# A change to a kernel

A Trainium2 kernel in Tile. Each change is traced through the code before it is run; then its result is given, and at the end why.

## The inputs

From the reference program:

~~~python
D_MODEL = 1024
BATCH = 1
SEQ = 1024
DEPTH = 1
DEC_BATCH = 8
DEC_SEQ = 4
PAST_LEN = 4096
PAGE_SIZE = 128
HEAD_DIM = 64
N_HEADS_A = 8
N_KV_A = 2
WINDOW_A = 128
B_PAIRS = ((128, 1), (512, 4), (2048, 16))
N_GROUPS_B = 3
HEADS_PER_GROUP_B = 4
POOL_WINDOWS = (2, 4, 8, 16)
POOL_GROUP_WIDTH = 64
POOL_STATE = 15
WIDTH_A = N_HEADS_A * HEAD_DIM
WIDTH_B = HEADS_PER_GROUP_B * HEAD_DIM
WIDTH_C = len(POOL_WINDOWS) * POOL_GROUP_WIDTH
PROJ_SIZES = (WIDTH_A, N_KV_A * HEAD_DIM, N_KV_A * HEAD_DIM, WIDTH_A,
              N_GROUPS_B * WIDTH_B, N_GROUPS_B * WIDTH_B, N_GROUPS_B * WIDTH_B, WIDTH_B,
              WIDTH_C, WIDTH_C, 3 * D_MODEL)
D_IN = 2 * WIDTH_A + 2 * N_KV_A * HEAD_DIM + 3 * N_GROUPS_B * WIDTH_B + WIDTH_B + 2 * WIDTH_C + 3 * D_MODEL
BLOCK = 128
RMS_EPS = 1e-6
NEG_INF = -1e30
kernel_name = 'hybrid_gated_swa_dilated_pool_step'
_drawn_inputs = setup_inputs
def setup_inputs(seed: int = 0) -> dict:
    key = jax.random.key(seed)
    ks = jax.random.split(key, 17)
    def nrm(k, shape, scale):
        return jax.random.normal(k, shape, jnp.float32) * scale
    kv_b = [(DEPTH, DEC_BATCH, 2, w, HEADS_PER_GROUP_B, HEAD_DIM) for (w, _) in B_PAIRS]
    return {
        'x_prompt': nrm(ks[0], (BATCH, SEQ, D_MODEL), 1.0),
        'x_sample': nrm(ks[1], (DEC_BATCH, DEC_SEQ, D_MODEL), 1.0),
        'state_a': nrm(ks[2], (DEPTH, DEC_BATCH, 2, WINDOW_A, N_KV_A, HEAD_DIM), 1.0),
        'state_b1': nrm(ks[3], kv_b[0], 1.0),
        'state_b2': nrm(ks[4], kv_b[1], 1.0),
        'state_b3': nrm(ks[5], kv_b[2], 1.0),
        'state_c': nrm(ks[6], (DEPTH, DEC_BATCH, POOL_STATE, WIDTH_C), 1.0),
        'norm_w': 1.0 + nrm(ks[7], (DEPTH, D_MODEL), 0.1),
        'final_norm_w': 1.0 + nrm(ks[8], (D_MODEL,), 0.1),
        'w_in': nrm(ks[9], (DEPTH, D_MODEL, D_IN), D_MODEL ** -0.5),
        'sink_a': nrm(ks[10], (DEPTH, N_HEADS_A), 0.5),
        'w_proj_a': nrm(ks[11], (DEPTH, WIDTH_A, D_MODEL), WIDTH_A ** -0.5),
        'w_proj_b': nrm(ks[12], (DEPTH, WIDTH_B, D_MODEL), WIDTH_B ** -0.5),
        'w_proj_c': nrm(ks[13], (DEPTH, WIDTH_C, D_MODEL), WIDTH_C ** -0.5),
        'w_pool': nrm(ks[14], (DEPTH, len(POOL_WINDOWS), POOL_GROUP_WIDTH, POOL_GROUP_WIDTH), POOL_GROUP_WIDTH ** -0.5),
        'pool_scale': 1.0 + nrm(ks[15], (DEPTH, WIDTH_C), 0.1),
        'w_out': nrm(ks[16], (DEPTH, D_MODEL, D_MODEL), 0.5 * D_MODEL ** -0.5),
    }
def setup_inputs(seed=0):
    import zlib
    import numpy as np
    out = dict(_drawn_inputs(seed))
    spreads = {}
    factors = {'sink_a': 8.0, 'pool_scale': 4.471}
    for name, (base, spread) in spreads.items():
        noise = np.random.default_rng([zlib.crc32(name.encode()), seed]).standard_normal(out[name].shape)
        drawn = base * np.exp(spread * noise) if base else spread * noise
        out[name] = jnp.asarray(drawn.astype(out[name].dtype))
    for name, factor in factors.items():
        out[name] = (out[name] * factor).astype(out[name].dtype)
    return out
~~~

## The kernel

This version passes the check below. Parts that the changes do not touch are left out, as marked.

~~~python
import numpy as np
import concourse.bass as bass
import concourse.tile as tile
from concourse import mybir
from concourse.masks import make_identity
F32 = mybir.dt.float32
F32R = mybir.dt.float32r
AF = mybir.ActivationFunctionType
ALU = mybir.AluOpType
PSUM = bass.MemoryType.PSUM
DRAM = bass.MemoryType.DRAM
D = 1024
L = 1024
NS = 32
NT = L + NS
CH = ((0, 384), (384, 384), (768, 288))
DIL = (1, 4, 16)
WIN = (128, 512, 2048)
EPS = 1e-6
BIG = 1e30
N_IN = 58
N_TILES = 66
def slopes(n):
    return np.float32(2.0) ** (np.float32(-8.0) * (np.arange(n, dtype=np.float32) + np.float32(1.0)) / np.float32(n))
SL_A = slopes(8)
SL_B = slopes(12)
def slope_of(pair, hd):
    if pair < 4:
        return float(SL_A[pair + 4 * hd])
    g, p = divmod(pair - 4, 2)
    return float(np.float32(SL_B[4 * g + 2 * p + hd]) * np.float32(DIL[g]))
# ... lines 32 to 34 left out
    def table(dist, ok):
        return np.where(ok, dist, BIG).astype(np.float32)
# ... lines 37 to 68 left out
def build(tc, x_p, x_s, w_in, w_pr, w_out, nw, fnw, sink, sinkrow, w_pool, pscale, st_a, st_b1, st_b2, st_b3, st_c,
# ... lines 70 to 72 left out
    pe, act, dve, pool, sp = nc.tensor, nc.scalar, nc.vector, nc.gpsimd, nc.sync
    st_b = (st_b1, st_b2, st_b3)
    o_bp = (b1_p, b2_p, b3_p)
    o_bs = (b1_s, b2_s, b3_s)
    def open_pool(name, bufs=1, **kw):
        cm = tc.tile_pool(name=name, bufs=bufs, **kw)
        return cm, cm.__enter__()
    def close(cm):
        cm.__exit__(None, None, None)
    psum_cm, psum = open_pool("psum", 2, space=PSUM)
    dram_cm, dram = open_pool("dram", 1, space=DRAM)
    const_cm, const = open_pool("const")
    xt_cm, xtp = open_pool("xt")
    wr_cm, wr = open_pool("wr")
    def bank(tag):
        return psum.tile([128, 512], F32, tag=tag, name=f"ps_{tag}")
# ... lines 89 to 97 left out
    def w_load(n):
        if n >= len(seq) or n in raws:
            return
        kind, i = seq[n]
        raw = wr.tile([128, 8, 128], F32, tag="raw", name="w_raw", bufs=1)
        (sp if n == 0 else act).dma_start(out=raw, in_=(w_in if kind == "in" else w_pr)[i])
        raws[n] = raw
    def w_split(n):
        if n >= len(seq) or n in splits:
            return
        w_load(n)
        raw = raws[n]
        if seq[n][0] == "in":
            hi = wr.tile([128, 8, 128], F32R, tag="whi", name="w_hi", bufs=2)
            lo = wr.tile([128, 8, 128], F32R, tag="wlo", name="w_lo", bufs=2)
            act.activation(out=hi, in_=raw, func=AF.Copy)
            dve.tensor_tensor(out=lo, in0=raw, in1=hi.bitcast(F32), op=ALU.subtract)
        else:
            hi = wp_pool[0].tile([128, 8, 128], F32R, tag="phi", name="p_hi")
            lo = wp_pool[0].tile([128, 8, 128], F32R, tag="plo", name="p_lo")
            act.activation(out=hi, in_=raw, func=AF.Copy, scale=0.25)
            dve.scalar_tensor_tensor(out=lo, in0=raw, scalar=0.25, in1=hi.bitcast(F32), op0=ALU.mult, op1=ALU.subtract)
        splits[n] = (hi, lo)
    wp_pool = [None]
    copies = []
    for n in range(8):
        for kv in range(2):
# ... lines 125 to 128 left out
        for kv in range(2):
# ... lines 130 to 133 left out
    def state_copy(k=1):
        for _ in range(k):
            if not copies:
                return
            dst, src = copies.pop()
            rows, cols = src.shape
            parts = 16
            sp.dma_start(out=dst.rearrange("r c -> (r c)").rearrange("(a b) -> a b", a=parts),
                         in_=src.rearrange("r c -> (r c)").rearrange("(a b) -> a b", a=parts))
    side = []
    def pump(k=1):
        for _ in range(k):
            while side:
                try:
                    next(side[0])
                    break
                except StopIteration:
                    side.pop(0)
            else:
                return
    waiting = []
    credit = [0.0]
    def later(ticks, fn):
        waiting.append([ticks, fn])
    def tick(rate):
        for w in waiting:
            w[0] -= 1
        while waiting and waiting[0][0] <= 0:
            waiting.pop(0)[1]()
        credit[0] += rate
        while credit[0] >= 1.0:
            credit[0] -= 1.0
            pump()
    def settle():
        while waiting:
            waiting.pop(0)[1]()
    def drain():
        settle()
        while side:
            pump()
    ident = const.tile([128, 128], F32, name="ident")
    make_identity(nc, ident)
    mhalf = const.tile([128, 1], F32, name="mhalf")
    pool.memset(mhalf, -0.5)
    sink_sb = const.tile([128, 8], F32, name="sink_sb")
    nsink = const.tile([128, 8], F32, name="nsink")
    sinkrow_sb = const.tile([128, 2], F32, name="sinkrow_sb")
    nsinkrow = const.tile([128, 2], F32, name="nsinkrow")
    pw_sb = const.tile([128, 2, 17], F32, name="pw_sb")
    psc_sb = const.tile([128, 2], F32, name="psc_sb")
    nm_a = const.tile([128, 64], F32, name="nm_a")
    z_a = const.tile([128, 64], F32, name="z_a")
    nm_b = [const.tile([128, 32], F32, name=f"nm_b{g}") for g in range(3)]
    z_b = [const.tile([128, 32], F32, name=f"z_b{g}") for g in range(3)]
    qsmp = const.tile([128, 10, 32], F32, name="qsmp")
    ksmp = const.tile([128, 7, 32], F32, name="ksmp")
    vnat = const.tile([32, 7, 128], F32, tag="reuse", name="vnat")
    usmp = const.tile([128, 2, 32], F32, name="usmp")
    osmp = const.tile([128, 6, 32], F32, name="osmp")
    o_scr = [dram.tile([128, 1024], F32, name=f"o_scr{p}") for p in range(10)]
    rz_scr = dram.tile([64, 128], F32, name="rz_scr")
    st_scr = [dram.tile([4, 8, 128], F32, name=f"st_scr{i}") for i in range(2)]
    w_scr = dram.tile([3, 32, 128], F32, name="w_scr")
    xh = xtp.tile([128, 8, NT], F32R, tag="xh", name="xh")
    xl = xtp.tile([128, 8, NT], F32R, tag="xl", name="xl")
    gc1_cm, gc1 = open_pool("gc1")
    up = [gc1.tile([128, 16 + NT], F32, tag=f"c{t}", name=f"up{t}") for t in range(2)]
    at_cm, at0 = open_pool("attn")
    nwb = at0.tile([128, D], F32, tag="bias", name="nwb", bufs=2)
    act.dma_start(out=nwb, in_=bass.AP(tensor=nw.tensor, offset=nw.offset, ap=[[0, 128], [1, D]]))
    def x_tile(i):
        rows = 128 if i < 8 else NS
        xt = at0.tile([128, D], F32, tag=f"q{i % 2}", name="x_nat", bufs=2)
        sp.dma_start(out=xt[:rows], in_=x_p[i * 128:(i + 1) * 128, :] if i < 8 else x_s)
        return xt
    def x_scale(i):
        rows = 128 if i < 8 else NS
        xt = xtiles.pop(i)
        sq = [at0.tile([128, 512], F32, tag="e", name="sq", bufs=4) for _ in range(2)]
        junk = at0.tile([128, D], mybir.dt.bfloat16, tag="pt", name="junk", bufs=3)
        ss = at0.tile([128, 2], F32, tag="ss", name="ss", bufs=3)
# ... lines 215 to 221 left out
    def x_turn(i):
        rows = 128 if i < 8 else NS
        sq = xscaled.pop(i)
        c0 = i * 128
        for half in range(2):
            ps = bank("t" if half else "s")
            v = ps.rearrange("p (k t) -> p k t", k=4)[:, :, :rows]
            for k in range(4):
                pe.transpose(ps[:, k * 128:k * 128 + rows], sq[half][:rows, k * 128:(k + 1) * 128], ident[:rows, :rows])
            h = xh[:, 4 * half:4 * half + 4, c0:c0 + rows]
            act.activation(out=h, in_=v, func=AF.Copy)
            dve.tensor_tensor(out=xl[:, 4 * half:4 * half + 4, c0:c0 + rows], in0=v, in1=h.bitcast(F32), op=ALU.subtract)
    xtiles, xscaled = {}, {}
    def proj_chunk(n, c0, cn, tag="pj"):
        hi, lo = splits[n]
        ps = bank(tag)
        step = 0
        for k in range(8):
            for a, b in ((hi, xh), (hi, xl), (lo, xh)):
                pe.matmul(ps[:, :cn], lhsT=a[:, k, :], rhs=b[:, k, c0:c0 + cn], start=(step == 0), stop=(step == 23))
                step += 1
            if k % 2 == 1:
                yield None
        yield ps
    def run_chunk(n, c0, cn, evac, rate):
        for ps in proj_chunk(n, c0, cn):
            if ps is None:
                tick(rate)
            else:
                evac(c0, cn, ps)
    def project(n, evac, rate=1.0, ncopy=2):
        w_split(n)
        w_split(n + 1)
        later(3, lambda: w_load(n + 2))
        state_copy(ncopy)
        for c0, cn in CH:
            run_chunk(n, c0, cn, evac, rate)
    def attn_pool():
        return at[0]
    at = [None]
    qt, kt, vt, bias_t = {}, {}, {}, {}
    def perm_dst(t, c0, n):
        u0, nu = c0 // 8, n // 8
        return t[:, :, u0:u0 + nu]
    def perm_src(v):
        return v.rearrange("p (u r) -> p r u", r=8)
    def evac_q(pair):
        tiles = [at[0].tile([128, 8, 128], F32R, tag=f"q{hd}", name=f"q{hd}", bufs=2) for hd in range(2)]
# ... lines 270 to 287 left out
    def kv_index(pair):
        return 0 if pair < 4 else pair - 3
    def out_cols(pair):
        p = (pair - 4) % 2
        return slice(128 * p, 128 * p + 128) if pair >= 4 else slice(0, 128)
    def evac_k(pair):
        k1 = [at[0].tile([128, 8, 128], F32R, tag=f"k1{hd}", name=f"k1{hd}", bufs=2) for hd in range(2)]
        k2 = [at[0].tile([128, 8, 128], F32R, tag=f"k2{hd}", name=f"k2{hd}", bufs=2) for hd in range(2)]
# ... lines 296 to 298 left out
        first = {-1: 896, 0: 896, 1: 512, 2: 0}[g]
        win = 128 if g < 0 else WIN[g]
        dst_t = a_p if g < 0 else o_bp[g]
        def evac(c0, cn, ps):
# ... lines 303 to 323 left out
            if lo_t < c0 + n:
                m = c0 + n - lo_t
                kst = at[0].tile([128, 384], F32, tag="kst", name="kst", bufs=2)
                act.activation(out=kst[:, :m], in_=ps[:, lo_t - c0:n], func=AF.Copy)
                def rows_out():
                    tp = bank("t")
                    for t in range(m // 128):
                        pe.transpose(tp[:, t * 128:(t + 1) * 128], kst[:, t * 128:(t + 1) * 128], ident)
                    ko = at[0].tile([128, 3, 128], F32, tag="ko", name="ko", bufs=2)
                    dve.tensor_copy(out=ko.rearrange("p t c -> p (t c)")[:, :m], in_=tp[:, :m])
                    r0 = win - L + lo_t
                    sp.dma_start(out=dst_t[0, r0:r0 + m, out_cols(pair)].rearrange("(t p) c -> p t c", p=128), in_=ko[:, :m // 128, :])
                later(4, rows_out)
        return evac
    def evac_v(pair):
        v = at[0].tile([128, 8, 128], F32, tag="v", name="v", bufs=3)
        vst = at[0].tile([128, 8, 128], F32, tag="vst", name="vst", bufs=1)
# ... lines 341 to 345 left out
        def evac(c0, cn, ps):
# ... lines 347 to 353 left out
            vs = at[0].tile([128, 32], F32, tag="vs", name="vs", bufs=2)
            act.activation(out=vs, in_=ps[:, n:n + NS], func=AF.Copy)
            def half_out(half):
                tp = bank("t")
                for t in range(4):
                    pe.transpose(tp[:, t * 128:(t + 1) * 128], vst[:, 4 * half + t, :], ident)
                act.activation(out=v[:, 4 * half:4 * half + 4, :].rearrange("p s c -> p (s c)"), in_=tp, func=AF.Copy)
            def sample_out():
                tp = bank("t")
                pe.transpose(tp[:32, :128], vs, ident)
                act.activation(out=vnat[:, vi, :], in_=tp[:32, :128], func=AF.Copy)
                oc = out_cols(pair)
                if g < 1:
                    sp.dma_start(out=dst_t[1, :, oc], in_=v[:, 7, :])
                else:
                    u0 = 64 if g == 1 else 0
                    r0 = 0 if g == 1 else 1024
                    dst = dst_t[1, r0:r0 + 8 * (128 - u0), oc].rearrange("(u r) c -> u r c", r=8)
                    sp.dma_start(out=dst, in_=v[u0:128, :, :])
# ... lines 373 to 376 left out
    def make_bias(pair):
        g = -1 if pair < 4 else (pair - 4) // 2
        nb = 2 if g == 1 else 1
        t = at[0].tile([128, 2, 2, 256], F32, tag="bias", name="bias", bufs=2)
        for hd in range(2):
# ... lines 382 to 390 left out
    def geometry(pair, b):
        g = -1 if pair < 4 else (pair - 4) // 2
        if g <= 0:
            if b == 0:
                return 0, 0, 128, 0, 128, [0]
            return 128 * (b - 1), 0, 256, 0, 0, [b - 1, b]
        if g == 1:
            h, c = divmod(b, 4)
            return 0, 0, 256, h, 0, [c, c + 4]
        c, h = divmod(b, 2)
        return 256 * c, 128 * h, 128, 0, 0, [b]
    e_t, pt_t, o_ps = {}, {}, {}
    def stats(pair, hd, b):
        if pair < 4:
            col = (2 * pair + hd) * 8 + b
            return nm_a[:, col:col + 1], z_a[:, col:col + 1]
        g, p = divmod(pair - 4, 2)
        col = (2 * p + hd) * 8 + b
        return nm_b[g][:, col:col + 1], z_b[g][:, col:col + 1]
    def emit_s(pair, b):
        key0, off, nk, h, boff, _ = geometry(pair, b)
        far = 6 <= pair < 8
        k1, k2 = kt[pair if pair >= 4 else 0]
        ps = bank("s")
        e = at[0].tile([128, 2, 256], F32, tag="e", name="e", bufs=4)
        for hd in range(2):
# ... lines 417 to 423 left out
        for hd in range(2):
# ... lines 425 to 432 left out
    def emit_t(pair, b):
# ... lines 434 to 437 left out
        for hd in range(2):
# ... lines 439 to 441 left out
        pt = at[0].tile([128, 512], F32, tag="pt", name="pt", bufs=3)
# ... lines 443 to 449 left out
    def emit_pv(pair, b):
        tiles = geometry(pair, b)[5]
# ... lines 452 to 456 left out
        ps = o_ps[0]
        c0 = (b % 4) * 128
# ... lines 459 to 463 left out
        if b % 4 == 3:
            half = b // 4
            os_ = at[0].tile([128, 512], F32, tag="os", name="os", bufs=2)
# ... lines 467 to 504 left out
    def flush_attention(pair):
        while done["o"] < 8 * (pair + 1):
            tick(1.0)
    def stats_a():
        t = at[0].tile([128, 64], F32, tag="sta", name="sta")
        dve.tensor_tensor(out=t.rearrange("p (i h b) -> p i h b", h=2, b=8), in0=nm_a.rearrange("p (i h b) -> p i h b", h=2, b=8),
                          in1=sink_sb.rearrange("p (h i) -> p i h", h=2).unsqueeze(3).to_broadcast([128, 4, 2, 8]), op=ALU.add)
        act.activation(out=t, in_=t, func=AF.Exp)
        dve.tensor_tensor(out=t, in0=t, in1=z_a, op=ALU.add)
        dve.reciprocal(out=t, in_=t)
        tp = bank("t")
        pe.transpose(tp[:64, :128], t, ident)
        r = at[0].tile([64, 128], F32, tag="str", name="str")
        dve.tensor_copy(out=r, in_=tp[:64, :128])
        sp.dma_start(out=rz_scr, in_=r)
    def stats_b1():
        for i, src in enumerate((nm_b[0], z_b[0])):
            tp = bank("t")
            pe.transpose(tp[:32, :128], src, ident)
            r = at[0].tile([64, 128], F32, tag="str", name="str")
            dve.tensor_copy(out=r[:32].rearrange("p (r u) -> p r u", r=8), in_=tp[:32, :128].rearrange("p (u r) -> p r u", r=8))
            for hd in range(4):
                sp.dma_start(out=st_scr[i][hd].rearrange("s (b u) -> b s u", u=16),
                             in_=r[8 * hd:8 * hd + 8].rearrange("b (s u) -> b s u", u=16))
    def stats_b(pl):
        nmr = pl.tile([32, 3, 128], F32, name="nmr")
        zr = pl.tile([32, 3, 128], F32, name="zr")
        tmp = pl.tile([32, 3, 128], F32, name="tmpr")
        for i, (dst, src) in enumerate(((nmr, nm_b), (zr, z_b))):
# ... lines 534 to 550 left out
        sp.dma_start(out=w_scr.rearrange("g r u -> r g u"), in_=nmr)
    def sample(pl):
        sb = pl.tile([128, 5, 160], F32, name="sb")
        sp.dma_start(out=sb, in_=c_sb.rearrange("p (t k) -> p t k", t=5))
        near = []
        def load_near(src):
            t = pl.tile([128, 8, 128], F32, tag="near", name="near", bufs=2)
            sp.dma_start(out=t, in_=src)
            near.append(t)
        load_near(kt_a)
        load_near(kt_b1[:, 0])
        qn = pl.tile([128, 10, 2, 32], F32, name="qn")
# ... lines 563 to 567 left out
        qm = pl.tile([128, 6, 2, 128], F32, tag="near_p", name="qm")
# ... lines 569 to 574 left out
        qd = [pl.tile([128, 2, 2, 512], F32, tag="diag", name="qd") for g in range(1)]
        st = pl.tile([128, 40], F32, name="sst")
        es = [pl.tile([128, 160], F32, name=f"es{t}") for t in range(5)]
        kv_tiles = {}
        def load_kv(what, g, nq):
            for half in range(2):
                n = 4 * half + nq
                t = pl.tile([128, 16 + L], F32, tag="kv", name="kv", bufs=5)[:, :1024]
                if what == "k":
                    sp.dma_start(out=t, in_=(kt_b2 if g == 1 else kt_b3)[n])
                else:
                    src = st_b[g][n, 1]
                    step = DIL[g]
                    v = src.rearrange("(j r) c -> j (r c)", r=step)[:, 0:4 * 256]
                    sp.dma_start(out=t, in_=v)
                kv_tiles[what, g, n] = t
# ... lines 591 to 593 left out
        def load_ahead(i):
            while nxt[0] < len(loads) and nxt[0] <= i:
                load_kv(*loads[nxt[0]])
                nxt[0] += 1
# ... lines 598 to 660 left out
        pm_all = pl.tile([128, 2, 2, 2, 128], F32, tag="near_p", name="pm")
        pm = [pm_all[:, t] for t in range(2)]
        pool.memset(pm_all, 0.0)
        pd = pl.tile([128, 2, 2, 512], F32, tag="diag", name="pd")
        pool.memset(pd, 0.0)
        pn = [None] * 5
        def probs(t):
# ... lines 668 to 671 left out
            pn[t] = pl.tile([32, 4, 32], F32, tag="pn", name="pn", bufs=2)
# ... lines 673 to 683 left out
        def pv_new(ps, t, start, stop):
            for half in range(2):
                for p in range(2):
                    r0 = 64 * p + 32 * half
                    vi = 0 if t < 2 else 2 * t - 3 + p
                    pe.matmul(ps[r0:r0 + 32, 0:128], lhsT=pn[t][:, 2 * p + half, :], rhs=vnat[:, vi, :], start=start, stop=stop)
        def finish(ps, o0):
            ot = pl.tile([128, 128], F32, tag="ot", name="ot", bufs=2)
            act.activation(out=ot, in_=ps[:, 0:128], func=AF.Copy)
            yield
            yield
            tp = bank("t")
            pe.transpose(tp[:, 0:128], ot, ident)
            for hh in range(2):
                hs = slice(64 * hh, 64 * hh + 64)
                dve.tensor_copy(out=osmp[hs, o0:o0 + 2, :].rearrange("p a (b t) -> p a b t", b=2),
                                in_=tp[hs, 0:128].rearrange("p (a b c) -> p a b c", a=2, b=2)[:, :, :, 16 * hh:16 * hh + 16])
        def pv_near(ps, t, start, stop):
            pv_new(ps, t, start, False)
            for nq in range(4):
                for half in range(2):
                    n = 4 * half + nq
                    for p in range(2):
                        r0 = 64 * p + 32 * half
                        rhs = near[3 if t < 2 else 4 + p][:, n, :]
                        pe.matmul(ps[r0:r0 + 32, 0:128], lhsT=pm[t % 2][:, p, half, 32 * nq:32 * nq + 32], rhs=rhs,
                                  start=False, stop=(stop and nq == 3))
                yield
# ... lines 712 to 721 left out
        ps = bank("o")
# ... lines 723 to 741 left out
        kn = pl.tile([32, 7, 128], F32, tag="kv", name="kn", bufs=5)
        for half in range(2):
            tp = bank("t")
            m = 4 if half == 0 else 3
            for i in range(m):
                pe.transpose(tp[:32, 128 * i:128 * i + 128], ksmp[:, 4 * half + i, :], ident)
            dve.tensor_copy(out=kn[:, 4 * half:4 * half + m, :].rearrange("p a c -> p (a c)"), in_=tp[:32, :128 * m])
            yield
        for kv, src in ((0, kn), (1, vnat)):
            for n in range(8):
                rows = slice(4 * n, 4 * n + 4)
                sp.dma_start(out=a_s[n, kv, 124:128, :], in_=src[rows, 0, :])
                for g in range(3):
                    w = WIN[g]
                    sp.dma_start(out=o_bs[g][n, kv, w - 4:w, :].rearrange("i (p c) -> i p c", p=2), in_=src[rows, 1 + 2 * g:3 + 2 * g, :])
            yield
    def pooling(pl, up, oc):
        wpl = [pl.tile([128, 128], F32, name=f"wpl{t}") for t in range(2)]
        diff = oc
        sa = pl.tile([128, 16 + L], F32, tag="kv", name="pool_sa", bufs=5)
        sbb = pl.tile([128, 16 + L], F32, tag="kv", name="pool_sb", bufs=5)
        for t in range(2):
            pool.memset(wpl[t], 0.0)
            for hh in range(2):
                hs = slice(64 * hh, 64 * hh + 64)
                sp.dma_start(out=wpl[t][hs, 64 * hh:64 * hh + 64], in_=w_pool[2 * t + hh])
        ext = pl.tile([128, 2, 8, 20], F32, name="ext")
        ea = pl.tile([128, 8, 20], F32, name="ext_a")
        eb = pl.tile([128, 8, 20], F32, name="ext_b")
        pool.memset(ext, 0.0)
        sp.dma_start(out=ext[:, :, :, 1:16], in_=ct)
        for t in range(2):
            dve.tensor_copy(out=ext[:, t, :, 16:20], in_=usmp[:, t, :].rearrange("p (n i) -> p n i", i=4))
        for t in range(2):
            u = up[t]
            n = 16 + L
            def window(dst, src, sh, base, upto, hs=slice(0, 128), eng=dve):
                eng.tensor_tensor(out=dst[hs, base:upto], in0=src[hs, base:upto], in1=src[hs, base - sh:upto - sh], op=ALU.add)
            if t == 0:
# ... lines 781 to 796 left out
            e = ext[:, t]
            def win_s(dst, src, sh, base, hs=slice(0, 128)):
                dve.tensor_tensor(out=dst[hs, :, base:20], in0=src[hs, :, base:20], in1=src[hs, :, base - sh:20 - sh], op=ALU.add)
            win_s(ea, e, 1, 2)
# ... lines 801 to 816 left out
        for t in range(2):
            tp = bank("t")
            pe.transpose(tp[:15, 0:128], up[t][:, 16 + L - 15:16 + L], ident)
            pe.transpose(tp[:32, 128:256], usmp[:, t, :], ident)
            uo = pl.tile([32, 256], F32, tag="uo", name="uo", bufs=2)
            dve.tensor_copy(out=uo[:15, 0:128], in_=tp[:15, 0:128])
            dve.tensor_copy(out=uo[:, 128:256], in_=tp[:32, 128:256])
            sp.dma_start(out=cp_o[:, 128 * t:128 * t + 128], in_=uo[:15, 0:128])
            for n in range(8):
                sp.dma_start(out=cs_o[n, 11:15, 128 * t:128 * t + 128], in_=uo[4 * n:4 * n + 4, 128:256])
            yield
        sp.dma_start(out=cs_o[:, 0:11, :], in_=st_c[:, 4:15, :])
    for i in range(4):
        xtiles[i] = x_tile(i)
        if i == 1:
            w_load(0)
    act.dma_start(out=sink_sb, in_=bass.AP(tensor=sink.tensor, offset=sink.offset, ap=[[0, 128], [1, 8]]))
    act.dma_start(out=sinkrow_sb, in_=sinkrow)
    act.dma_start(out=pw_sb, in_=c_pw.rearrange("p (t k) -> p t k", t=2))
# ... lines 836 to 841 left out
    at[0] = at0
    ek, ev = evac_k(0), evac_v(0)
    nx = 2
    for c0, cn in ((0, 256), (256, 256), (512, 256), (768, 288)):
# ... lines 846 to 866 left out
    dist_sb[0] = at[0].tile([128, 896], F32, name="dist")
    sp.dma_start(out=dist_sb[0], in_=c_dist)
# ... lines 869 to 877 left out
        pair = 4 + pr
# ... lines 879 to 890 left out
    def evac_u(t):
        def evac(c0, cn, ps):
            m = min(cn, L - c0)
            act.activation(out=up[t][:, 16 + c0:16 + c0 + m], in_=ps[:, :m], func=AF.Copy)
            if cn > m:
                act.activation(out=usmp[:, t, :], in_=ps[:, m:m + NS], func=AF.Copy)
        return evac
# ... lines 898 to 902 left out
    gc2_cm, gc2 = open_pool("gc2")
    gl_cm, gl = open_pool("gl")
    s1_cm, s1 = open_pool("mid1")
    t1c = [gc2.tile([128, NT], F32, tag=f"d{t}", name=f"t1c{t}") for t in range(2)]
    t1 = [gl.tile([128, NT], F32, tag=f"l{i}", name=f"t1_{i}") for i in range(6)]
    oc = [s1.tile([128, NT], F32, name=f"diff{t}") for t in range(2)]
    ghi, glo = [None] * 8, [None] * 8
    def silu2(dst):
        def evac(c0, cn, ps):
            d = dst[:, c0:c0 + cn]
            act.activation(out=d, in_=ps[:, :cn], func=AF.Tanh, scale=0.5)
            dve.scalar_tensor_tensor(out=d, in0=d, scalar=1.0, in1=ps[:, :cn], op0=ALU.add, op1=ALU.mult)
        return evac
    def split_gate(i, g, hp, htag, lp, ltag):
        ghi[i] = hp.tile([128, 16 + NT if htag[0] == "c" else NT], F32R, tag=htag, name=f"ghi{i}")
        glo[i] = lp.tile([128, NT], F32R, tag=ltag, name=f"glo{i}")
        act.activation(out=ghi[i][:, :NT], in_=g, func=AF.Copy)
        dve.tensor_tensor(out=glo[i], in0=g, in1=ghi[i][:, :NT].bitcast(F32), op=ALU.subtract)
    def middle():
# ... lines 922 to 924 left out
        for _ in range(4):
            yield
        py = pooling(s1, up, oc)
        for _ in range(6):
            next(py)
            yield
        for _ in range(10):
# ... lines 932 to 934 left out
        for _ in smp:
# ... lines 936 to 940 left out
        zt = s1.tile([128, 16 + L], F32, tag="kv", name="zt", bufs=5)
        pool.memset(zt, 0.0)
        for kv in range(2):
            for h in range(2):
                sp.dma_start(out=b3_p[kv, 512 * h:512 * h + 512, :].rearrange("(p a) c -> p (a c)", a=4), in_=zt[:, :1024])
    gc_done = [0]
    side.append(middle())
    for t in range(2):
        project(26 + t, silu2(t1c[t]), 1.0)
        gc_done[0] = t + 1
    for i in range(4):
        project(28 + i, silu2(t1[i]), 2.5)
    drain()
    close(s1_cm)
    gh_cm, gh = open_pool("gh")
    s2_cm, s2 = open_pool("mid2")
    def bcast_row(dst, src2d, row0):
        for hd in range(2):
            a = src2d[row0 + 8 * hd:row0 + 8 * hd + 8, :]
            sp.dma_start(out=dst[64 * hd:64 * hd + 64, :],
                         in_=bass.AP(tensor=a.tensor, offset=a.offset, ap=[[0, 64], [1, 1024]]))
    def load_o(pair, rows, row0, tag):
        t = s2.tile([128, NT], F32, tag=tag, name=tag, bufs=2)
        w = s2.tile([128, 1024], F32, tag="wb", name="wb", bufs=2)
        sp.dma_start(out=t[:, :L], in_=o_scr[pair])
        bcast_row(w, rows, row0)
        return t, w
    def gates_ab():
        loaded = [load_o(i, rz_scr, 16 * i, "on") for i in range(2)]
        for i in range(4):
            o, w = loaded.pop(0)
            pool.tensor_tensor(out=o[:, :L], in0=o[:, :L], in1=w, op=ALU.mult)
            if i < 2:
                loaded.append(load_o(i + 2, rz_scr, 16 * (i + 2), "on"))
            dve.tensor_copy(out=o[:, L:NT], in_=osmp[:, i, :])
            dve.tensor_tensor(out=o, in0=o, in1=t1[i], op=ALU.mult)
            split_gate(i, o, gh, f"h{i}", gl, f"l{i}")
            yield
        for p in range(2):
            o = s2.tile([128, NT], F32, tag="on", name="on", bufs=2)
            first = None
            for g in range(3):
                t, w = load_o(4 + 2 * g + p, w_scr[g], 16 * p, "ob")
                pool.tensor_tensor(out=t[:, :L], in0=t[:, :L], in1=w, op=ALU.mult)
                if g == 0:
                    first = t
                elif g == 1:
                    dve.tensor_tensor(out=first[:, :L], in0=first[:, :L], in1=t[:, :L], op=ALU.add)
                else:
                    dve.tensor_tensor(out=o[:, :L].rearrange("p (u r) -> p r u", r=8), in0=first[:, :L].rearrange("p (r u) -> p r u", r=8),
                                      in1=t[:, :L].rearrange("p (r u) -> p r u", r=8), op=ALU.add)
            dve.tensor_copy(out=o[:, L:NT], in_=osmp[:, 4 + p, :])
            yield
            while gb_done[0] <= p:
                yield
            dve.tensor_tensor(out=o, in0=o, in1=t1[4 + p], op=ALU.mult)
            split_gate(4 + p, o, gh, f"h{4 + p}", gl, f"l{4 + p}")
            yield
    gb_done = [0]
    side.append(gates_ab())
    for p in range(2):
        project(32 + p, silu2(t1[4 + p]), 0.5)
        gb_done[0] = p + 1
    drain()
    close(s2_cm)
    m_cm, mp = open_pool("merge")
    wp_pool[0] = mp
    m_t = mp.tile([128, 8, NT], F32, name="m")
    rng = ((0, 4), (4, 6), (6, 8))
    def branch(n_pr, c0, cn, br):
        hi, lo = splits[n_pr]
        pp = bank("s")
        k0, k1 = rng[br]
        step, last = 0, 3 * (k1 - k0) - 1
        for k in range(k0, k1):
            for a, b in ((hi, ghi), (hi, glo), (lo, ghi)):
                pe.matmul(pp[:, :cn], lhsT=a[:, k, :], rhs=b[k][:, c0:c0 + cn], start=(step == 0), stop=(step == last))
                step += 1
        return pp
    def merge_gate(ps, cn):
        th = mp.tile([128, 384], F32, tag="mth", name="mth", bufs=3)
        act.activation(out=th[:, :cn], in_=ps[:, :cn], func=AF.Tanh, scale=0.5)
        return th
    def merge_add(j, br, c0, cn, th, pp):
        dst = m_t[:, 7 - j, c0:c0 + cn]
        out = dst if br == 0 else th[:, :cn]
        dve.scalar_tensor_tensor(out=out, in0=th[:, :cn], scalar=1.0, in1=pp[:, :cn], op0=ALU.add, op1=ALU.mult)
        if br:
            pool.tensor_tensor(out=dst, in0=dst, in1=th[:, :cn], op=ALU.add)
    def project_once(n, c0, cn, tag="pj"):
        for ps in proj_chunk(n, c0, cn, tag):
            pass
        return ps
    wo = [None] * 8
    def out_load(k, pl, tag, **kw):
        raw = pl.tile([128, 1024], F32, tag=tag, name="wo_raw", **kw)
        sp.dma_start(out=raw, in_=w_out[k])
        return raw
    def out_split(k, raw, p1, t1_, p2, t2_):
        hi = p1.tile([128, 1024], F32R, tag=t1_, name=f"wo_hi{k}")
        lo = p2.tile([128, 1024], F32R, tag=t2_, name=f"wo_lo{k}")
        act.activation(out=hi, in_=raw, func=AF.Copy)
        dve.tensor_tensor(out=lo, in0=raw, in1=hi.bitcast(F32), op=ALU.subtract)
        wo[k] = (hi, lo)
    for j in range(8):
        n0 = 34 + 4 * j
        for br, n in enumerate((n0, n0 + 2, n0 + 3)):
            w_split(n)
            if br == 0:
                w_split(n0 + 1)
                w_load(n0 + 2)
            state_copy(2)
            if j == 7 and br == 1:
                w_split(n + 1)
                r = [out_load(0, wr, "raw", bufs=1), out_load(1, gh, "h3"), out_load(2, gl, "l3")]
            elif j == 7 and br == 2:
                out_split(3, r[0], gh, "h4", gl, "l4")
                out_split(4, r[1], gh, "h5", gl, "l5")
                r = [r[2], out_load(6, wr, "raw", bufs=1), out_load(7, wr, "whi", bufs=2)]
            if j == 7 and br == 2:
                ths = []
                for (c0, cn), tag in zip(CH, ("pj", "pj", "o")):
                    ths.append(merge_gate(project_once(n, c0, cn, tag), cn))
                mh = xtp.tile([128, 8, NT], F32R, tag="xh", name="mh")
                ml = xtp.tile([128, 8, NT], F32R, tag="xl", name="ml")
                for (c0, cn), th in zip(CH, ths):
                    merge_add(j, br, c0, cn, th, branch(n0 + 1, c0, cn, br))
                continue
            for ci, (c0, cn) in enumerate(CH):
                ps = project_once(n, c0, cn)
                th = merge_gate(ps, cn)
                if ci == 1:
                    w_split(n0 + (2, 3, 4)[br])
                if ci == 2 and br < 2:
                    w_load(n0 + (3, 4)[br])
                if ci == 2 and br == 2:
                    w_load(n0 + 5)
                merge_add(j, br, c0, cn, th, branch(n0 + 1, c0, cn, br))
                if j == 7 and br == 1:
                    out_split(ci, r[ci], gh, f"h{ci}", gl, f"l{ci}")
                    if ci == 0:
                        r[0] = out_load(3, wr, "raw", bufs=1)
                    else:
                        r[ci] = out_load(3 + ci, gh if ci == 1 else gl, "h3" if ci == 1 else "l3")
    while copies:
        state_copy(1)
    out_split(5, r[0], gc1, "c0", gc2, "d0")
    out_split(6, r[1], gc1, "c1", gc2, "d1")
    out_split(7, r[2], gh, "h3", gl, "l3")
    fw = mp.tile([128, 1024], F32, tag="phi", name="fw")
    sp.dma_start(out=fw, in_=bass.AP(tensor=fnw.tensor, offset=fnw.offset, ap=[[0, 128], [1, 1024]]))
    tiles = [8, 0, 1, 2, 3, 4, 5, 6, 7]
    def m_split(i, k0, k1):
        rows = 128 if i < 8 else NS
        s = slice(128 * i, 128 * i + rows)
        act.activation(out=mh[:, k0:k1, s], in_=m_t[:, k0:k1, s], func=AF.Copy)
        dve.tensor_tensor(out=ml[:, k0:k1, s], in0=m_t[:, k0:k1, s], in1=mh[:, k0:k1, s].bitcast(F32), op=ALU.subtract)
    m_split(8, 1, 8)
    m_split(8, 0, 1)
    m_split(0, 0, 8)
    parts = ((mh, 0), (ml, 0), (mh, 1))
    for ti, i in enumerate(tiles):
        rows = 128 if i < 8 else NS
        t0 = 128 * i
        last = ti == 8
        xr = wr.tile([128, 1024], F32, tag="whi", name="x_res", bufs=2)
        sp.dma_start(out=xr[:rows], in_=x_p[t0:t0 + 128, :] if i < 8 else x_s)
        ss = const.tile([128, 4], F32, tag="fss", name="fss", bufs=2)
        sq = wr.tile([128, 1024], F32, tag="wlo", name="sq_o", bufs=2)
        banks = [bank("pj"), bank("o")]
        def out_mm(k, si, h):
            a, b = parts[si]
            slot = k if last else (k + 1) % 8
            pe.matmul(banks[h][:rows, :], lhsT=a[:, slot, t0:t0 + rows], rhs=wo[7 - slot][b][:, 512 * h:512 * h + 512],
                      start=(k == 0 and si == 0), stop=(k == 7 and si == 2))
        def out_half(h):
            hs = slice(512 * h, 512 * h + 512)
            dve.tensor_tensor(out=xr[:rows, hs], in0=xr[:rows, hs], in1=banks[h][:rows, :], op=ALU.add)
            act.activation(out=sq[:rows, hs], in_=xr[:rows, hs], func=AF.Square, accum_out=ss[:rows, h:h + 1])
        if last:
            for h in range(2):
                for k in range(8):
# ... lines 1123 to 1125 left out
        else:
# ... lines 1127 to 1130 left out
            if ti + 2 < 9:
                m_split(tiles[ti + 2], 0, 8)
            for h in range(2):
                out_half(h)
        pool.tensor_tensor(out=ss[:rows, 2:3], in0=ss[:rows, 0:1], in1=ss[:rows, 1:2], op=ALU.add)
        pool.tensor_scalar(out=ss[:rows, 2:3], in0=ss[:rows, 2:3], scalar1=1.0 / D, scalar2=EPS, op0=ALU.mult, op1=ALU.add)
        pool.tensor_tensor(out=ss[:rows, 3:4], in0=ss[:rows, 2:3], in1=mhalf[:rows], op=ALU.pow)
        dst = y_p[t0:t0 + 128, :] if i < 8 else y_s
        for h in range(2):
            hs = slice(512 * h, 512 * h + 512)
            dve.scalar_tensor_tensor(out=sq[:rows, hs], in0=xr[:rows, hs], scalar=ss[:rows, 3:4], in1=fw[:rows, hs], op0=ALU.mult, op1=ALU.mult)
            (act if last and h else sp).dma_start(out=dst[:, hs], in_=sq[:rows, hs])
    for cm in (m_cm, gh_cm, gl_cm, gc2_cm, gc1_cm, wr_cm, xt_cm, const_cm, dram_cm, psum_cm):
# ... lines 1144 to 1148 left out
    def pair_cols(base, i):
        return np.concatenate([w[:, base + 64 * i:base + 64 * i + 64], w[:, base + 64 * (i + 4):base + 64 * (i + 4) + 64]], axis=1)
# ... lines 1151 to 1164 left out
        for br in range(3):
            c = 4352 + 1024 * br + 128 * j
            blocks.append(w[:, c:c + 128])
    w_in = np.stack(blocks).reshape(N_IN, 8, 128, 128).transpose(0, 2, 1, 3)
    pa = f["w_proj_a"][0].reshape(8, 64, D)
    rows = [np.concatenate([pa[i], pa[i + 4]], axis=0) for i in range(4)]
# ... lines 1171 to 1180 left out
    def far(s, step):
        k = s[:, 0].reshape(8, 128, step, 2, 128)[:, :, :4]
        return k.transpose(0, 4, 2, 3, 1).reshape(8, 128, 1024)
# ... lines 1184 to 1194 left out
_OUTS = [
# ... lines 1196 to 1202 left out
def kernel(**inputs):
# ... lines 1204 to 1207 left out
    for name, a in lay_out(inputs):
        a = np.ascontiguousarray(a)
        arrays[f"in_{name}"] = a
        args.append(nc.dram_tensor(f"in_{name}", a.shape, mybir.dt.from_np(a.dtype), kind="ExternalInput").ap())
    for name, shape, _ in _OUTS:
        args.append(nc.dram_tensor(f"out_{name}", shape, F32, kind="ExternalOutput").ap())
# ... lines 1214 to 1219 left out
~~~

## The check

Each version is built for the chip and then run in the instruction-level simulator with its race detector on. The run must end, and the outputs must be finite and agree with the reference within bounds. A version can fail by a data race, a semaphore race, a deadlock, NaN or inf, wrong values, a read of memory that it has not written, or a refusal by the build. The simulator fills memory that was never written with NaN and refuses most reads of bytes that still belong to an earlier tile. Tile gives a tile its slot at its first write; tiles of one tag take their slots in the order in which the code first writes them, while other ready work may be reordered; a deadlock over slots is found when the kernel is built.

## Change 1, to the kernel above

~~~diff
--- before.py
+++ after.py
@@ -748,12 +748,10 @@
             dve.tensor_copy(out=kn[:, 4 * half:4 * half + m, :].rearrange("p a c -> p (a c)"), in_=tp[:32, :128 * m])
             yield
         for kv, src in ((0, kn), (1, vnat)):
-            for n in range(8):
-                rows = slice(4 * n, 4 * n + 4)
-                sp.dma_start(out=a_s[n, kv, 124:128, :], in_=src[rows, 0, :])
-                for g in range(3):
-                    w = WIN[g]
-                    sp.dma_start(out=o_bs[g][n, kv, w - 4:w, :].rearrange("i (p c) -> i p c", p=2), in_=src[rows, 1 + 2 * g:3 + 2 * g, :])
+            sp.dma_start(out=a_s[:, kv, 124:128, :], in_=src[:, 0, :])
+            for g in range(3):
+                w = WIN[g]
+                sp.dma_start(out=o_bs[g][:, kv, w - 4:w, :], in_=src[:, 1 + 2 * g:3 + 2 * g, :].rearrange("r p c -> r (p c)"))
             yield
     def pooling(pl, up, oc):
         wpl = [pl.tile([128, 128], F32, name=f"wpl{t}") for t in range(2)]
@@ -822,8 +820,7 @@
             dve.tensor_copy(out=uo[:15, 0:128], in_=tp[:15, 0:128])
             dve.tensor_copy(out=uo[:, 128:256], in_=tp[:32, 128:256])
             sp.dma_start(out=cp_o[:, 128 * t:128 * t + 128], in_=uo[:15, 0:128])
-            for n in range(8):
-                sp.dma_start(out=cs_o[n, 11:15, 128 * t:128 * t + 128], in_=uo[4 * n:4 * n + 4, 128:256])
+            sp.dma_start(out=cs_o[:, 11:15, 128 * t:128 * t + 128], in_=uo[:, 128:256])
             yield
         sp.dma_start(out=cs_o[:, 0:11, :], in_=st_c[:, 4:15, :])
     for i in range(4):
@@ -953,59 +950,59 @@
     drain()
     close(s1_cm)
     gh_cm, gh = open_pool("gh")
-    s2_cm, s2 = open_pool("mid2")
-    def bcast_row(dst, src2d, row0):
+    m_cm, mp = open_pool("merge")
+    wp_pool[0] = mp
+    m_t = [None] * 8
+    def slot_tile(i, name):
+        return mp.tile([128, NT], F32, tag=f"m{i}", name=name)
+    for j in range(2):
+        m_t[j] = slot_tile(j, f"m_{j}")
+    def load_o(pair, rows, row0, o_slot, w_slot):
+        t = slot_tile(o_slot, "o_in")
+        sp.dma_start(out=t[:, :L], in_=o_scr[pair])
+        w = slot_tile(w_slot, "w_in")
         for hd in range(2):
-            a = src2d[row0 + 8 * hd:row0 + 8 * hd + 8, :]
-            sp.dma_start(out=dst[64 * hd:64 * hd + 64, :],
-                         in_=bass.AP(tensor=a.tensor, offset=a.offset, ap=[[0, 64], [1, 1024]]))
-    def load_o(pair, rows, row0, tag):
-        t = s2.tile([128, NT], F32, tag=tag, name=tag, bufs=2)
-        w = s2.tile([128, 1024], F32, tag="wb", name="wb", bufs=2)
-        sp.dma_start(out=t[:, :L], in_=o_scr[pair])
-        bcast_row(w, rows, row0)
-        return t, w
+            a = rows[row0 + 8 * hd:row0 + 8 * hd + 8, :]
+            sp.dma_start(out=w[64 * hd:64 * hd + 64, :L], in_=bass.AP(tensor=a.tensor, offset=a.offset, ap=[[0, 64], [1, 1024]]))
+        pool.tensor_tensor(out=t[:, :L], in0=t[:, :L], in1=w[:, :L], op=ALU.mult)
+        return t
+    def idle(n):
+        for _ in range(n):
+            yield
     def gates_ab():
-        loaded = [load_o(i, rz_scr, 16 * i, "on") for i in range(2)]
+        o = [load_o(0, rz_scr, 0, 2, 4), load_o(1, rz_scr, 16, 3, 5)]
+        yield from idle(8)
         for i in range(4):
-            o, w = loaded.pop(0)
-            pool.tensor_tensor(out=o[:, :L], in0=o[:, :L], in1=w, op=ALU.mult)
+            t = o.pop(0)
+            dve.tensor_copy(out=t[:, L:NT], in_=osmp[:, i, :])
+            dve.tensor_tensor(out=t, in0=t, in1=t1[i], op=ALU.mult)
+            yield
+            split_gate(i, t, gh, f"h{i}", gl, f"l{i}")
             if i < 2:
-                loaded.append(load_o(i + 2, rz_scr, 16 * (i + 2), "on"))
-            dve.tensor_copy(out=o[:, L:NT], in_=osmp[:, i, :])
-            dve.tensor_tensor(out=o, in0=o, in1=t1[i], op=ALU.mult)
-            split_gate(i, o, gh, f"h{i}", gl, f"l{i}")
-            yield
+                o.append(load_o(i + 2, rz_scr, 16 * (i + 2), 2 + i, 4 + i))
+            yield from idle(3 if i % 2 == 0 else 5)
+        gates_done[0] = 1
         for p in range(2):
-            o = s2.tile([128, NT], F32, tag="on", name="on", bufs=2)
-            first = None
-            for g in range(3):
-                t, w = load_o(4 + 2 * g + p, w_scr[g], 16 * p, "ob")
-                pool.tensor_tensor(out=t[:, :L], in0=t[:, :L], in1=w, op=ALU.mult)
-                if g == 0:
-                    first = t
-                elif g == 1:
-                    dve.tensor_tensor(out=first[:, :L], in0=first[:, :L], in1=t[:, :L], op=ALU.add)
-                else:
-                    dve.tensor_tensor(out=o[:, :L].rearrange("p (u r) -> p r u", r=8), in0=first[:, :L].rearrange("p (r u) -> p r u", r=8),
-                                      in1=t[:, :L].rearrange("p (r u) -> p r u", r=8), op=ALU.add)
+            parts = [load_o(4 + 2 * g + p, w_scr[g], 16 * p, *((2, 3), (4, 5), (6, 7))[g]) for g in range(3)]
+            yield from idle(10)
+            dve.tensor_tensor(out=parts[0][:, :L], in0=parts[0][:, :L], in1=parts[1][:, :L], op=ALU.add)
+            yield from idle(3)
+            o = slot_tile(3, "o_sum")
+            dve.tensor_tensor(out=o[:, :L].rearrange("p (u r) -> p r u", r=8), in0=parts[0][:, :L].rearrange("p (r u) -> p r u", r=8),
+                              in1=parts[2][:, :L].rearrange("p (r u) -> p r u", r=8), op=ALU.add)
             dve.tensor_copy(out=o[:, L:NT], in_=osmp[:, 4 + p, :])
-            yield
             while gb_done[0] <= p:
                 yield
             dve.tensor_tensor(out=o, in0=o, in1=t1[4 + p], op=ALU.mult)
+            yield
             split_gate(4 + p, o, gh, f"h{4 + p}", gl, f"l{4 + p}")
-            yield
-    gb_done = [0]
+            gates_done[0] = p + 2
+            yield
+    gb_done, gates_done = [0], [0]
     side.append(gates_ab())
     for p in range(2):
-        project(32 + p, silu2(t1[4 + p]), 0.5)
+        project(32 + p, silu2(t1[4 + p]), 1.0)
         gb_done[0] = p + 1
-    drain()
-    close(s2_cm)
-    m_cm, mp = open_pool("merge")
-    wp_pool[0] = mp
-    m_t = mp.tile([128, 8, NT], F32, name="m")
     rng = ((0, 4), (4, 6), (6, 8))
     def branch(n_pr, c0, cn, br):
         hi, lo = splits[n_pr]
@@ -1022,15 +1019,11 @@
         act.activation(out=th[:, :cn], in_=ps[:, :cn], func=AF.Tanh, scale=0.5)
         return th
     def merge_add(j, br, c0, cn, th, pp):
-        dst = m_t[:, 7 - j, c0:c0 + cn]
+        dst = m_t[j][:, c0:c0 + cn]
         out = dst if br == 0 else th[:, :cn]
         dve.scalar_tensor_tensor(out=out, in0=th[:, :cn], scalar=1.0, in1=pp[:, :cn], op0=ALU.add, op1=ALU.mult)
         if br:
             pool.tensor_tensor(out=dst, in0=dst, in1=th[:, :cn], op=ALU.add)
-    def project_once(n, c0, cn, tag="pj"):
-        for ps in proj_chunk(n, c0, cn, tag):
-            pass
-        return ps
     wo = [None] * 8
     def out_load(k, pl, tag, **kw):
         raw = pl.tile([128, 1024], F32, tag=tag, name="wo_raw", **kw)
@@ -1042,8 +1035,11 @@
         act.activation(out=hi, in_=raw, func=AF.Copy)
         dve.tensor_tensor(out=lo, in0=raw, in1=hi.bitcast(F32), op=ALU.subtract)
         wo[k] = (hi, lo)
+    r = {}
     for j in range(8):
         n0 = 34 + 4 * j
+        if j >= 2:
+            m_t[j] = slot_tile(j, f"m_{j}")
         for br, n in enumerate((n0, n0 + 2, n0 + 3)):
             w_split(n)
             if br == 0:
@@ -1051,53 +1047,56 @@
                 w_load(n0 + 2)
             state_copy(2)
             if j == 7 and br == 1:
-                w_split(n + 1)
-                r = [out_load(0, wr, "raw", bufs=1), out_load(1, gh, "h3"), out_load(2, gl, "l3")]
+                w_split(n0 + 3)
+                r[0] = out_load(0, wr, "raw", bufs=1)
+                r[1] = out_load(1, gh, "h3")
+                r[2] = out_load(2, gl, "l3")
             elif j == 7 and br == 2:
-                out_split(3, r[0], gh, "h4", gl, "l4")
-                out_split(4, r[1], gh, "h5", gl, "l5")
-                r = [r[2], out_load(6, wr, "raw", bufs=1), out_load(7, wr, "whi", bufs=2)]
-            if j == 7 and br == 2:
-                ths = []
-                for (c0, cn), tag in zip(CH, ("pj", "pj", "o")):
-                    ths.append(merge_gate(project_once(n, c0, cn, tag), cn))
-                mh = xtp.tile([128, 8, NT], F32R, tag="xh", name="mh")
-                ml = xtp.tile([128, 8, NT], F32R, tag="xl", name="ml")
-                for (c0, cn), th in zip(CH, ths):
-                    merge_add(j, br, c0, cn, th, branch(n0 + 1, c0, cn, br))
-                continue
+                out_split(3, r[3], gh, "h4", gl, "l4")
+                out_split(4, r[4], gh, "h5", gl, "l5")
+                r[6] = out_load(6, wr, "raw", bufs=1)
+                r[7] = out_load(7, wr, "whi", bufs=2)
+            ths = []
             for ci, (c0, cn) in enumerate(CH):
-                ps = project_once(n, c0, cn)
-                th = merge_gate(ps, cn)
+                for ps in proj_chunk(n, c0, cn):
+                    if ps is None:
+                        tick(1.0)
+                ths.append(merge_gate(ps, cn))
                 if ci == 1:
                     w_split(n0 + (2, 3, 4)[br])
-                if ci == 2 and br < 2:
-                    w_load(n0 + (3, 4)[br])
-                if ci == 2 and br == 2:
-                    w_load(n0 + 5)
-                merge_add(j, br, c0, cn, th, branch(n0 + 1, c0, cn, br))
+                if ci == 2:
+                    w_load(n0 + (3, 4, 5)[br])
                 if j == 7 and br == 1:
                     out_split(ci, r[ci], gh, f"h{ci}", gl, f"l{ci}")
                     if ci == 0:
-                        r[0] = out_load(3, wr, "raw", bufs=1)
+                        r[3] = out_load(3, wr, "raw", bufs=1)
                     else:
-                        r[ci] = out_load(3 + ci, gh if ci == 1 else gl, "h3" if ci == 1 else "l3")
+                        r[3 + ci] = out_load(3 + ci, gh if ci == 1 else gl, "h3" if ci == 1 else "l3")
+            if j == 7 and br == 2:
+                mh = xtp.tile([128, 8, NT], F32R, tag="xh", name="mh")
+                ml = xtp.tile([128, 8, NT], F32R, tag="xl", name="ml")
+            if j == 0:
+                while gates_done[0] < (1, 3, 3)[br]:
+                    pump()
+            for (c0, cn), th in zip(CH, ths):
+                merge_add(j, br, c0, cn, th, branch(n0 + 1, c0, cn, br))
+    drain()
     while copies:
         state_copy(1)
-    out_split(5, r[0], gc1, "c0", gc2, "d0")
-    out_split(6, r[1], gc1, "c1", gc2, "d1")
-    out_split(7, r[2], gh, "h3", gl, "l3")
+    out_split(5, r[5], gc1, "c0", gc2, "d0")
+    out_split(6, r[6], gc1, "c1", gc2, "d1")
+    out_split(7, r[7], gh, "h3", gl, "l3")
     fw = mp.tile([128, 1024], F32, tag="phi", name="fw")
     sp.dma_start(out=fw, in_=bass.AP(tensor=fnw.tensor, offset=fnw.offset, ap=[[0, 128], [1, 1024]]))
     tiles = [8, 0, 1, 2, 3, 4, 5, 6, 7]
-    def m_split(i, k0, k1):
+    def m_split(i, ks):
         rows = 128 if i < 8 else NS
         s = slice(128 * i, 128 * i + rows)
-        act.activation(out=mh[:, k0:k1, s], in_=m_t[:, k0:k1, s], func=AF.Copy)
-        dve.tensor_tensor(out=ml[:, k0:k1, s], in0=m_t[:, k0:k1, s], in1=mh[:, k0:k1, s].bitcast(F32), op=ALU.subtract)
-    m_split(8, 1, 8)
-    m_split(8, 0, 1)
-    m_split(0, 0, 8)
+        for k in ks:
+            act.activation(out=mh[:, k, s], in_=m_t[k][:, s], func=AF.Copy)
+            dve.tensor_tensor(out=ml[:, k, s], in0=m_t[k][:, s], in1=mh[:, k, s].bitcast(F32), op=ALU.subtract)
+    m_split(8, range(8))
+    m_split(0, range(8))
     parts = ((mh, 0), (ml, 0), (mh, 1))
     for ti, i in enumerate(tiles):
         rows = 128 if i < 8 else NS
@@ -1110,8 +1109,7 @@
         banks = [bank("pj"), bank("o")]
         def out_mm(k, si, h):
             a, b = parts[si]
-            slot = k if last else (k + 1) % 8
-            pe.matmul(banks[h][:rows, :], lhsT=a[:, slot, t0:t0 + rows], rhs=wo[7 - slot][b][:, 512 * h:512 * h + 512],
+            pe.matmul(banks[h][:rows, :], lhsT=a[:, k, t0:t0 + rows], rhs=wo[k][b][:, 512 * h:512 * h + 512],
                       start=(k == 0 and si == 0), stop=(k == 7 and si == 2))
         def out_half(h):
             hs = slice(512 * h, 512 * h + 512)
@@ -1129,7 +1127,7 @@
                     for h in range(2):
                         out_mm(k, si, h)
             if ti + 2 < 9:
-                m_split(tiles[ti + 2], 0, 8)
+                m_split(tiles[ti + 2], range(8))
             for h in range(2):
                 out_half(h)
         pool.tensor_tensor(out=ss[:rows, 2:3], in0=ss[:rows, 0:1], in1=ss[:rows, 1:2], op=ALU.add)
~~~

### Trace

1. The diff in order.
   - `sample`: eight DMAs per output become one. Sources are `kn` and `vnat` [32,7,128]; destinations are `a_s` and `o_bs[g]`.
   - `pooling`: one DMA `cs_o[:, 11:15, ...]` from `uo[:, 128:256]`.
   - Pool `mid2` goes. `merge` opens right after `gh`, with tags m0..m7 of [128,NT].
   - `load_o` and `gates_ab` move to those tags with new idling, and `gates_done` is new. The drain before the merge goes.
   - `m_t` becomes eight tiles, and `merge_add` uses index j.
   - `project_once` goes. The merge loop gathers three `ths` and then does three `merge_add`.
   - `r` becomes a dict, while `m_split` and `out_mm` use direct k.

2. State rows. For kv=0, `a_s[:, 0, 124:128, :]` is [8,4,128] and `kn[:, 0, :]` is [32,128], so both have 4096 elements. Flat order: destination (n,i,c), source row r=4n+i. Row 0 goes to n=0,i=0; row 13 goes to n=3,i=1; row 31 goes to n=7,i=3. The old `rows = slice(4 * n, 4 * n + 4)` gives the same map. For g=2 the source is columns 5..6, [32,256], and the destination is [8,4,256] at 2044..2047. Channel p*128+c matches the old `(p c)`.

3. Is [8,4,128] against [32,128] legal for one DMA? The SBUF side keeps partition in dim 0 with 32 steps of one row, so it does not break the Trainium skill's DMA rule that a non-leading SBUF dim must not step partitions. Element counts agree and each destination element is named once. Every printed DMA whose shapes can be formed has equal shapes on both sides, so whether the builder takes unequal ranks is not shown. This stays a residual risk. For `cs_o`, `uo` rows 0..31 of columns 128:256 are written by `dve.tensor_copy(out=uo[:, 128:256], in_=tp[:32, 128:256])`, so the source is complete.

4. Space. Old `merge`: m 8*1056*4 = 33792, phi and plo 4096 each, mth 3*1536 = 4608, together 46592 bytes. New: eight tags of 4224 = 33792 plus the same others, 46592. The pools below it are the same ones that lay below the old `merge`, so the peak does not grow. The final close order starts with `m_cm`, then `gh_cm`, which matches the opening order.

5. Slots in `gates_ab`, part A. Pair 0 takes o in m2 and w in m4; pair 1 takes m3 and m5. At i=0, t(m2) is multiplied by `t1[0]` and split, and then `load_o(2, ..., 2, 4)` is issued. Both old occupants have had their last reader issued: w(m4) in the pool multiply, t(m2) in `split_gate`. At i=1, pair 3 takes m3 and m5. At i=2 and i=3 the list pops pairs 2 and 3 in order. `t[:, L:NT]` is written from `osmp` before the full-width multiply.

6. Part B, p=0: (2,3),(4,5),(6,7). m2 and m3 were released by the splits of pairs 2 and 3. `o_sum` takes m3, whose w was read by the g=0 pool multiply. The sum reads only `:L` of m2 and m6, and `o` is written over `:L` and `L:NT` before its full read. At p=1, w takes m3 again; `split_gate(4, ...)` is issued before that. Could one slot need its own later reader? No: every new first write follows the old tile's last read in code order.

7. `split_gate` shares l{i} between `t1[i]` and `glo[i]`. The multiply that reads `t1[i]` comes before the yield and `glo` after it, so l{i} becomes free. For p=1, `while gb_done[0] <= p` holds until `project(33)` has written all of `t1[5]`.

8. Are gate operands named before branches use them? At j=0, br=0, `while gates_done[0] < (1, 3, 3)[br]: pump()` holds until 1, set after `split_gate` of i=3, and branch 0 reads k 0..3. At br=1 it holds until 3, set after `split_gate(5, ...)`, and k 4..5 are then present. Both projections have finished, so `gb_done` is 2 and the loop ends. The k 6..7 gates come from `middle` (partly left out), drained earlier as before.

9. `m_t[2]` is first written at j=2, after `gates_done` reached 3, so m2's gate tiles have all been read. m0 and m1, the only ones written at j=0 and 1, are never lent to gates. At j=7, m7 follows w of g=2, also long read.

10. Dropped drain and `later`. `project(33)` queues `w_load(35)` at 3 ticks; each chunk yields None 4 times, 12 ticks in all, so it fires inside. Raw 34 is split at the start of `project(33)`, so raw 35 gets the single buffer. `wp_pool[0]` is set before `w_split(35)`.

11. Weight slots. At j=0: 36 is split during 34's chunk 1 into 33's whi slot; 37 during 36, into 34's; 38 during 37, into 36's. Each old tile's matmuls precede. phi for 39 comes at j=1, after the three branch-2 calls read 35. mth has 3 buffers and three `ths`; the next br's gates reuse them after the `merge_add` calls.

12. j=7 (n0=62). At br=1, 65 splits into 62's slot; h3 and l3 take raws 1 and 2, and branch 0 for j=7 was already issued at the end of br=0. `out_split` 0..2 uses h0..h2, likewise dead. r[3] goes to raw, r[4] to h3 after split 1, r[5] to l3 after split 2. Branch 1 reads h4 and h5 at the end of br=1; `out_split` 3 and 4 claim them at br=2. r[7] takes 64's whi slot. `mh` and `ml` claim xh and xl after the last projection. Splits 5 and 6 on c0, d0, c1, d1 follow branch 2. Split 7 uses h3 and l3 after raws 4 and 5 were read.

13. PSUM: `pj` rotates two banks, each read by the tanh before reuse; `branch` uses `s`, the gates none. There is still one accumulation group per bank. `for ps in proj_chunk` leaves the bank as its last value.

14. Values: `m_t[j]` goes to `mh[:, j]`, and `out_mm` pairs slot k with `wo[k]`; the old form paired 7-j with `wo[7-slot]`, the same pairing. The left-out callers at 1123 to 1130 pass (k, si, h), as the printed `out_mm(k, si, h)` shows for one of them. `m_split` covers tiles 8 and 0, then ti+2, so each is ready first.

15. Weighing: slot reuse, gate readiness, weights and index pairing all close. The riskiest slot access is `o_sum` in m3 beside the p=1 weights, closed by `split_gate(4 + p, ...)` preceding the next `load_o`. The remaining doubt is the build's view of the [8,4,x] against [32,x] DMAs. Forecast: the version should pass, with a build refusal as the likeliest alternative.

Verdict before the run: it passes the check (chance of passing: 76 in 100).

### Result

The version passed the check.

## Why change 1 passed

A near version deadlocked:

~~~text
DeadlockException: Deadlock detected!
Tile wo_raw_9306 (needed by I-9307, InstDMACopy from kernel.py::1030) is waiting for a slot of tag 'raw' of pool 'wr' (bufs=1); all of that tag's slots are held by wo_raw_9269.
Tile ps_pj_9469 (needed by I-9470, InstMatmult from kernel.py::241) is waiting for a slot of tag 'pj' of pool 'psum' (bufs=2); all of that tag's slots are held by ps_pj_9415, ps_pj_9442.
If the tiles on a line above must be live at the same time, raise bufs= for their tag or give some of them another tag.
  line 1212, in kernel: with tile.TileContext(nc) as tc:
~~~

From that version to this one:

~~~diff
--- before.py
+++ after.py
@@ -1084,7 +1084,7 @@
     while copies:
         state_copy(1)
-    out_split(5, r[0], gc1, "c0", gc2, "d0")
-    out_split(6, r[1], gc1, "c1", gc2, "d1")
-    out_split(7, r[2], gh, "h3", gl, "l3")
+    out_split(5, r[5], gc1, "c0", gc2, "d0")
+    out_split(6, r[6], gc1, "c1", gc2, "d1")
+    out_split(7, r[7], gh, "h3", gl, "l3")
     fw = mp.tile([128, 1024], F32, tag="phi", name="fw")
     sp.dma_start(out=fw, in_=bass.AP(tensor=fnw.tensor, offset=fnw.offset, ap=[[0, 128], [1, 1024]]))
~~~

Change 1 turns the list `r` into a dict, so an old key still names its old tile. Tag `raw` of pool `wr` has `bufs=1`. It serves `r[0]`, then `r[3] = out_load(3, wr, "raw", bufs=1)`, then `r[6]`. In this version `out_split(ci, r[ci], ...)` at ci 0 is the last reader of `r[0]`, and `out_split(3, r[3], ...)` is the last of `r[3]`. The final splits read `r[5]`, `r[6]` and `r[7]`, whose tiles are still live.

The near version ended with `out_split(5, r[0], gc1, "c0", gc2, "d0")`. That is a read of tile 0 written after the loads of tiles 3 and 6 into the same tag. Its slot cannot be freed until split 5, while split 3 waits for the load of tile 3 into that slot. The message shows this: `wo_raw_9306`, likely `r[3]`, waits for the slot held by `wo_raw_9269`, likely `r[0]`. The `pj` line is likely a result: gate tanhs queued on ScalarE behind a stuck split keep both banks. `r[1]` and `r[2]` were also stale, on `h3` and `l3`; the message names neither.

The deciding rule is in the message: a tile waits while all slots of its tag are held.

On a chip. No chip run of this version is shown, and a pass in the simulator leaves that open.

The trace in hindsight. Step 12 decided it. It follows `raw`, `h3` and `l3` through j=7 and has split 7 come "after raws 4 and 5 were read". It never quotes the keys of the last three splits, though, nor says which tile split 6 reads, so the riskiest place is closed only by implication. Step 15 ranks the `m3` reuse highest instead. The result settles step 3's doubt: the build takes [8,4,x] against [32,x]. Steps 8 and 14 lean on left-out lines, `middle` and some calls of `out_mm`.

To carry over. When a list whose entries are overwritten becomes a dict with one key per tile, check that every later read names the new key. A stale key on a `bufs=1` tag keeps a slot that an earlier consumer's tile needs.
